# A change to a kernel

A Trainium2 kernel in Tile. Each change is traced through the code before it is run; then its result is given, and at the end why.

## The inputs

From the reference program:

~~~python
D_MODEL = 1024
BATCH = 1
SEQ = 256
DEPTH = 1
N_HEADS_ATT = 8
HEAD_DIM_ATT = 64
ATT_WIDTH = N_HEADS_ATT * HEAD_DIM_ATT
MOBA_BLOCK = 256
MOBA_TOPK = 3
MOBA_QCHUNK = 16
N_HEADS_RW = 8
HEAD_DIM_RW = 64
RW_WIDTH = N_HEADS_RW * HEAD_DIM_RW
DECAY_LORA = 64
ICLR_LORA = 64
VMIX_LORA = 32
RW_SHIFT_WIDTH = 3 * RW_WIDTH + DECAY_LORA + ICLR_LORA
IN_WIDTHS = (ATT_WIDTH, ATT_WIDTH, ATT_WIDTH, ATT_WIDTH, RW_SHIFT_WIDTH, RW_WIDTH, D_MODEL, D_MODEL)
D_IN = 4 * ATT_WIDTH + RW_SHIFT_WIDTH + RW_WIDTH + 2 * D_MODEL
RMS_EPS = 1e-6
GN_EPS = 64e-5
L2_EPS = 1e-12
NEG_INF = -1e30
kernel_name = "hybrid_moba_rwkv7_gated_block"
_drawn_inputs = setup_inputs
def setup_inputs(seed: int = 0) -> dict:
    key = jax.random.key(seed)
    ks = jax.random.split(key, 24)
    f32 = jnp.float32
    L, D, Lv = DEPTH, D_MODEL, DEPTH - 1
    def nrm(k, shape, scale):
        return jax.random.normal(k, shape, f32) * scale
    return {
        "x": nrm(ks[0], (BATCH, SEQ, D), 1.0),
        "norm_pre": 1.0 + nrm(ks[1], (L, D), 0.05),
        "norm_post": 1.0 + nrm(ks[2], (L, D), 0.05),
        "w_in": nrm(ks[3], (L, D, D_IN), D ** -0.5),
        "rw_mu": jax.random.uniform(ks[4], (L, RW_SHIFT_WIDTH), f32, 0.0, 1.0),
        "rw_w0": jax.random.uniform(ks[5], (L, RW_WIDTH), f32, -6.0, 0.5),
        "rw_w_up": nrm(ks[6], (L, DECAY_LORA, RW_WIDTH), 0.1 * DECAY_LORA ** -0.5),
        "rw_a0": nrm(ks[7], (L, RW_WIDTH), 0.5),
        "rw_a_up": nrm(ks[8], (L, ICLR_LORA, RW_WIDTH), 0.5 * ICLR_LORA ** -0.5),
        "rw_k_k": 0.85 + nrm(ks[9], (L, RW_WIDTH), 0.05),
        "rw_k_a": 1.0 + nrm(ks[10], (L, RW_WIDTH), 0.05),
        "rw_r_k": nrm(ks[11], (L, RW_WIDTH), 0.1),
        "rw_ln_g": 1.0 + nrm(ks[12], (L, RW_WIDTH), 0.05),
        "rw_ln_b": nrm(ks[13], (L, RW_WIDTH), 0.02),
        "rw_vmix_down": nrm(ks[14], (Lv, D, VMIX_LORA), D ** -0.5),
        "rw_vmix_mu": jax.random.uniform(ks[15], (Lv, VMIX_LORA), f32, 0.0, 1.0),
        "rw_vmix_up": nrm(ks[16], (Lv, VMIX_LORA, RW_WIDTH), 0.5 * VMIX_LORA ** -0.5),
        "rw_vmix0": nrm(ks[17], (Lv, RW_WIDTH), 0.5),
        "w_up_att": nrm(ks[18], (L, ATT_WIDTH, D), ATT_WIDTH ** -0.5),
        "w_up_rw": nrm(ks[19], (L, RW_WIDTH, D), RW_WIDTH ** -0.5),
        "w_out": nrm(ks[20], (L, D, D), D ** -0.5),
    }
def setup_inputs(seed=0):
    import zlib
    import numpy as np
    out = dict(_drawn_inputs(seed))
    spreads = {}
    factors = {'rw_w_up': 8.0, 'rw_ln_b': 4.428}
    for name, (base, spread) in spreads.items():
        noise = np.random.default_rng([zlib.crc32(name.encode()), seed]).standard_normal(out[name].shape)
        drawn = base * np.exp(spread * noise) if base else spread * noise
        out[name] = __import__('jax').numpy.asarray(drawn.astype(out[name].dtype))
    for name, factor in factors.items():
        out[name] = (out[name] * factor).astype(out[name].dtype)
    return out
~~~

## The kernel

This version passes the check below.

~~~python
from contextlib import ExitStack
import concourse.bass as bass
import concourse.tile as tile
from concourse import mybir
from concourse.masks import make_identity
from concourse._compat import with_exitstack
F32 = mybir.dt.float32
F32R = mybir.dt.float32r
I32 = mybir.dt.int32
AF = mybir.ActivationFunctionType
ALU = mybir.AluOpType
PSUM = bass.MemoryType.PSUM
DRAM = bass.MemoryType.DRAM
P = 128
T = 256
D = 1024
KD = D // P
NP = 4
C = 64
NCH = T // C
DECAY_SCALE = 0.6065306597126334
RMS_EPS = 1e-6
GN_EPS = 64e-5
BIG = 1e33
DMA_SLOTS, SUB_STEPS = 3, 2
LOOKAHEAD = 3
PV_NPRE, PV_MU, PV_W0, PV_A0, PV_KK, PV_KA, PV_RK, PV_LNG, PV_LNB = 0, 8, 21, 25, 29, 33, 37, 41, 45
PV_N = 49
@with_exitstack
def block_kernel(ctx: ExitStack, tc: tile.TileContext, x, wp, pv, lora, npost, out, dbg=None):
    nc = tc.nc
    const = ctx.enter_context(tc.tile_pool(name="const", bufs=1))
    wraw_p = ctx.enter_context(tc.tile_pool(name="wraw", bufs=4))
    whi_p = ctx.enter_context(tc.tile_pool(name="whi", bufs=3))
    wlo_p = ctx.enter_context(tc.tile_pool(name="wlo", bufs=3))
    tmp = ctx.enter_context(tc.tile_pool(name="tmp", bufs=2))
    ps_mm = ctx.enter_context(tc.tile_pool(name="ps_mm", bufs=3, space=PSUM))
    ps_sm = ctx.enter_context(tc.tile_pool(name="ps_sm", bufs=5, space=PSUM))
    dram = ctx.enter_context(tc.tile_pool(name="dscratch", bufs=1, space=DRAM))
    def mmps():
        return ps_mm.tile([P, 512], F32, name="mmps")
    def smps():
        return ps_sm.tile([P, 512], F32, name="smps")
    def ct(shape, name, dt=F32):
        return const.tile(shape, dt, name=name)
    def tt(shape, name, dt=F32, bufs=None):
        return tmp.tile(shape, dt, name=name, **({} if bufs is None else {"bufs": bufs}))
    def tg():
        return tmp.tile([P, T], F32, name="gen", bufs=10)
    def p4(ps):
        return ps[:, 0:NP * C].rearrange("p (q n) -> p q n", q=NP)
    nc.scalar.preload_act_table_set("sqrt_and_others")
    xt = [tt([P, D], "slot") for _ in range(2)]
    for i in range(2):
        nc.sync.dma_start(out=xt[i], in_=x[i * P:(i + 1) * P, :])
    pvt = ct([P, PV_N], "pvt")
    nc.scalar.dma_start(out=pvt, in_=pv)
    lor = ct([P, 512], "lor")
    def pvc(off, j):
        return pvt[:, off + j:off + j + 1]
    ident = ct([P, P], "ident")
    make_identity(nc, ident)
    eps_rms = ct([P, 1], "eps_rms")
    nc.gpsimd.memset(eps_rms, RMS_EPS)
    eps_gn = ct([P, 1], "eps_gn")
    nc.gpsimd.memset(eps_gn, GN_EPS)
    onesb = ct([P, P], "onesb")
    nc.gpsimd.memset(onesb, 0.0)
    nc.gpsimd.memset(onesb[0:64, 0:64], 1.0)
    nc.gpsimd.memset(onesb[64:128, 64:128], 1.0)
    cent = ct([P, 64], "cent")
    for h in range(2):
        nc.gpsimd.tensor_scalar(out=cent[64 * h:64 * h + 64, :], in0=ident[64 * h:64 * h + 64, 64 * h:64 * h + 64],
                                scalar1=1.0, scalar2=-1.0 / 64, op0=ALU.mult, op1=ALU.add)
    msk = ct([P, P], "msk")
    nc.gpsimd.memset(msk, 1.0)
    for h in range(2):
        nc.gpsimd.affine_select(out=msk[64 * h:64 * h + 64, 0:64], in_=msk[64 * h:64 * h + 64, 0:64], pattern=[[1, 64]],
                                compare_op=ALU.is_gt, fill=0.0, base=0, channel_multiplier=-1)
        nc.gpsimd.affine_select(out=msk[64 * h:64 * h + 64, 64:128], in_=msk[64 * h:64 * h + 64, 64:128], pattern=[[1, 64]],
                                compare_op=ALU.is_ge, fill=0.0, base=0, channel_multiplier=-1)
    rst = ct([P, T], "rst")
    nc.gpsimd.memset(rst, 1.0)
    nc.gpsimd.memset(rst.rearrange("p (c t) -> p c t", c=NCH)[:, :, 0:1], 0.0)
    dist = ct([P, T], "dist")
    nc.gpsimd.iota(dist, pattern=[[-1, T]], base=P, channel_multiplier=1, allow_small_or_imprecise_dtypes=True)
    nc.gpsimd.affine_select(out=dist, in_=dist, pattern=[[-1, T]], compare_op=ALU.is_ge, fill=BIG, base=P, channel_multiplier=1)
    qsc = ct([P, NP], "qsc")
    for h in range(8):
        nc.gpsimd.memset(qsc[64 * (h % 2):64 * (h % 2) + 64, h // 2:h // 2 + 1], -0.125 * 2.0 ** (h + 1))
    omu = ct([P, 13], "omu")
    nc.vector.tensor_scalar(out=omu, in0=pvt[:, PV_MU:PV_MU + 13], scalar1=-1.0, scalar2=1.0, op0=ALU.mult, op1=ALU.add)
    oka = ct([P, 4], "oka")
    nc.vector.tensor_scalar(out=oka, in0=pvt[:, PV_KA:PV_KA + 4], scalar1=-1.0, scalar2=1.0, op0=ALU.mult, op1=ALU.add)
    ready = []
    issued = [0]
    last_split = []
    def split_tiles(b):
        if b >= wp.shape[0] - 4:
            return last_split.pop(0)
        return whi_p.tile([P, 1024], F32R, name="whi"), wlo_p.tile([P, 1024], F32R, name="wlo")
    def wblock():
        while len(ready) < LOOKAHEAD and issued[0] < wp.shape[0]:
            raw = wraw_p.tile([P, 1024], F32, name="wraw")
            nc.sync.dma_start(out=raw, in_=wp[issued[0]])
            issued[0] += 1
            hi, lo = split_tiles(issued[0] - 1)
            n = 4 if issued[0] == 1 else 1
            for q in range(n):
                qs = slice(q * 1024 // n, (q + 1) * 1024 // n)
                nc.scalar.copy(out=hi[:, qs], in_=raw[:, qs])
                nc.vector.tensor_tensor(out=lo[:, qs], in0=raw[:, qs], in1=hi[:, qs], op=ALU.subtract)
            ready.append((hi, lo))
        return ready.pop(0)
    def mm3(o, lh, ll, rh, rl, first, last):
        nc.tensor.matmul(out=o, lhsT=lh, rhs=rh, start=first, stop=False)
        nc.tensor.matmul(out=o, lhsT=lh, rhs=rl, start=False, stop=False)
        nc.tensor.matmul(out=o, lhsT=ll, rhs=rh, start=False, stop=last)
    hh = ct([P, KD, T], "hh", F32R)
    hl = ct([P, KD, T], "hl", F32R)
    ss = ct([P, 4], "ss")
    rs = ct([P, 2], "rs")
    sq = [tt([P, NCH, P], "ar").rearrange("p a b -> p (a b)") for _ in range(2)]
    for i in range(2):
        nc.scalar.activation(out=sq[0], in_=xt[i][:, 0:512], func=AF.Square, accum_out=ss[:, 2 * i:2 * i + 1])
        nc.vector.scalar_tensor_tensor(out=sq[1], in0=xt[i][:, 512:D], scalar=1.0, in1=xt[i][:, 512:D], op0=ALU.mult, op1=ALU.mult,
                                       accum_out=ss[:, 2 * i + 1:2 * i + 2])
        nc.vector.tensor_tensor(out=rs[:, i:i + 1], in0=ss[:, 2 * i:2 * i + 1], in1=ss[:, 2 * i + 1:2 * i + 2], op=ALU.add)
        nc.scalar.activation(out=rs[:, i:i + 1], in_=rs[:, i:i + 1], func=AF.Sqrt, scale=1.0 / D, bias=eps_rms)
        nc.vector.reciprocal(out=rs[:, i:i + 1], in_=rs[:, i:i + 1])
    for j in range(0, KD, 2):
        cs_ = slice(j * P, (j + 2) * P)
        nc.scalar.activation(out=xt[0][:, cs_], in_=xt[0][:, cs_], func=AF.Copy if False else AF.Identity, scale=rs[:, 0:1])
        nc.vector.tensor_scalar(out=xt[1][:, cs_], in0=xt[1][:, cs_], scalar1=rs[:, 1:2], scalar2=None, op0=ALU.mult)
        for jj in (j, j + 1):
            ps = smps()
            for i in range(2):
                nc.tensor.transpose(out=ps[:, i * P:(i + 1) * P], in_=xt[i][:, jj * P:(jj + 1) * P], identity=ident)
            nc.scalar.activation(out=hh[:, jj, :], in_=ps[:, 0:T], func=AF.Identity, scale=pvc(PV_NPRE, jj))
            nc.vector.scalar_tensor_tensor(out=hl[:, jj, :], in0=ps[:, 0:T], scalar=pvc(PV_NPRE, jj), in1=hh[:, jj, :],
                                           op0=ALU.mult, op1=ALU.subtract)
    nc.scalar.dma_start(out=lor, in_=lora)
    def proj_tile():
        hi, lo = wblock()
        ps = mmps()
        for k in range(KD):
            mm3(ps[:, 0:T], hi[:, k * P:(k + 1) * P], lo[:, k * P:(k + 1) * P], hh[:, k, :], hl[:, k, :], k == 0, k == KD - 1)
        return ps[:, 0:T]
    def shift(ps, m, dst):
        nc.scalar.activation(out=dst, in_=ps, func=AF.Identity, scale=omu[:, m:m + 1])
        nc.vector.scalar_tensor_tensor(out=dst[:, 1:T], in0=ps[:, 0:T - 1], scalar=pvc(PV_MU, m), in1=dst[:, 1:T],
                                       op0=ALU.mult, op1=ALU.add)
    ARE = ct([P, NP, NCH, P], "ARE")
    ARO = ct([P, NP, NCH, P], "ARO")
    SCE = ct([P, NP, NCH, P], "SCE")
    SCO = ct([P, NP, NCH, P], "SCO")
    BK = ct([P, NP, NCH, 3 * C], "BK")
    BKt = ct([P, 3, 2, NP, C], "BKt")
    SVE = ct([P, NCH, NP, C], "SVE")
    SVO = ct([P, NCH, NP, C], "SVO")
    UVE = ct([P, NCH, NP, C], "UVE")
    UVO = ct([P, NCH, NP, C], "UVO")
    X64 = ct([P, NP, NCH, C], "X64")
    Gc = ct([P, NP, NCH, 1], "Gc")
    bonv = ct([P, NP, T], "bonv")
    gz = ct([P, NP, T], "gz")
    nc.gpsimd.memset(SVE[0:64, 0], 0.0)
    nc.gpsimd.memset(SVO[64:128, 0], 0.0)
    nc.gpsimd.memset(X64[32:64, :, :, 0:32], 0.0)
    nc.gpsimd.memset(X64[96:128, :, :, 0:32], 0.0)
    wda = ct([P, T], "wda")
    sgs, aas = [], []
    def c4(ap):
        return ap.rearrange("p (c t) -> p c t", c=NCH)
    def lora_phase():
        ps = proj_tile()
        shift(ps, 12, wda)
        nc.scalar.activation(out=wda[0:64, :], in_=wda[0:64, :], func=AF.Tanh)
        for p in range(NP):
            pl = smps()
            nc.tensor.matmul(out=pl[:, 0:T], lhsT=lor[0:64, p * P:(p + 1) * P], rhs=wda[0:64, :], start=True, stop=True)
            sg = tt([P, T], "sg", bufs=4)
            nc.scalar.activation(out=sg, in_=pl[:, 0:T], func=AF.Sigmoid, bias=pvc(PV_W0, p))
            pa = smps()
            nc.tensor.matmul(out=pa[:, 0:T], lhsT=lor[64:128, p * P:(p + 1) * P], rhs=wda[64:128, :], start=True, stop=True)
            aa = tt([P, T], "aa", bufs=4)
            nc.scalar.activation(out=aa, in_=pa[:, 0:T], func=AF.Sigmoid, bias=pvc(PV_A0, p))
            sgs.append(sg)
            aas.append(aa)
    ks, rs_, vs = [None] * NP, [None] * NP, [None] * NP
    def k_phase(p):
        ps = proj_tile()
        k = tt([P, T], "k")
        shift(ps, 4 + p, k)
        ks[p] = k
    def r_phase(p):
        ps = proj_tile()
        r = tt([P, T], "r")
        shift(ps, p, r)
        rs_[p] = r
    def v_phase(p):
        ps = proj_tile()
        v = tt([P, T], "v")
        shift(ps, 8 + p, v)
        vs[p] = v
    def pair_phase(p):
        cs = tg()
        nc.vector.tensor_tensor_scan(out=cs, data0=rst, data1=sgs[p], initial=0.0, op0=ALU.mult, op1=ALU.add)
        Gl = tt([P, NCH, C + 1], "Gl")
        nc.gpsimd.memset(Gl[:, :, 0:1], 1.0)
        nc.scalar.activation(out=Gl[:, :, 1:C + 1], in_=c4(cs), func=AF.Exp, scale=-DECAY_SCALE)
        nc.gpsimd.tensor_copy(out=Gc[:, p], in_=Gl[:, :, C:C + 1])
        gi = tg()
        nc.scalar.activation(out=gi, in_=cs, func=AF.Exp, scale=DECAY_SCALE)
        yield
        k2 = tg()
        nc.scalar.activation(out=k2, in_=ks[p], func=AF.Square, scale=pvc(PV_KK, p))
        pn = smps()
        nc.tensor.matmul(out=pn[:, 0:T], lhsT=onesb, rhs=k2, start=True, stop=True)
        rn = tg()
        nc.vector.tensor_scalar(out=rn, in0=pn[:, 0:T], scalar1=1e-24, scalar2=None, op0=ALU.max)
        nc.vector.reciprocal(out=rn, in_=rn)
        kap = tg()
        nc.scalar.activation(out=kap, in_=ks[p], func=AF.Identity, scale=pvc(PV_KK, p))
        km = tg()
        nc.scalar.activation(out=km, in_=aas[p], func=AF.Identity, scale=pvc(PV_KA, p), bias=oka[:, p:p + 1])
        nc.vector.tensor_tensor(out=km, in0=km, in1=ks[p], op=ALU.mult)
        yield
        ar = tt([P, NCH, P], "ar")
        nc.vector.scalar_tensor_tensor(out=ar[:, :, 0:C], in0=c4(kap), scalar=-1.0, in1=Gl[:, :, 0:C], op0=ALU.mult, op1=ALU.mult)
        nc.vector.tensor_tensor(out=ar[:, :, C:2 * C], in0=c4(rs_[p]), in1=Gl[:, :, 1:C + 1], op=ALU.mult)
        nc.sync.dma_start(out=ARE[0:64, p], in_=ar[0:64])
        nc.sync.dma_start(out=ARO[64:128, p], in_=ar[64:128])
        yield
        nc.vector.tensor_tensor(out=BK[:, p, :, C:2 * C], in0=c4(km), in1=c4(gi), op=ALU.mult)
        nc.vector.tensor_tensor(out=kap, in0=kap, in1=aas[p], op=ALU.mult)
        nc.vector.tensor_tensor(out=gi, in0=gi, in1=rn, op=ALU.mult)
        nc.vector.tensor_tensor(out=BK[:, p, :, 0:C], in0=c4(kap), in1=c4(gi), op=ALU.mult)
        nc.sync.dma_start(out=BK[64:128, p, :, 2 * C:3 * C], in_=BK[64:128, p, :, 0:C])
        yield
        rk = tg()
        nc.vector.scalar_tensor_tensor(out=rk, in0=rs_[p], scalar=pvc(PV_RK, p), in1=km, op0=ALU.mult, op1=ALU.mult)
        pb = smps()
        nc.tensor.matmul(out=pb[:, 0:T], lhsT=onesb, rhs=rk, start=True, stop=True)
        nc.vector.tensor_tensor(out=bonv[:, p, :], in0=pb[:, 0:T], in1=vs[p], op=ALU.mult)
        yield
        pvv = smps().rearrange("p (c n) -> p c n", c=8)
        for c in range(NCH):
            nc.tensor.matmul(out=pvv[64:128, c, :], lhsT=vs[p][0:64, c * C:(c + 1) * C], rhs=cent[0:64, :], start=True, stop=True)
            nc.tensor.matmul(out=pvv[0:64, c, :], lhsT=vs[p][64:128, c * C:(c + 1) * C], rhs=cent[64:128, :], start=True, stop=True)
        for sl, a, b in ((slice(64, 128), SVE, UVE), (slice(0, 64), SVO, UVO)):
            nc.scalar.copy(out=a[sl, :, p, :], in_=pvv[sl, 0:NCH, :])
            nc.sync.dma_start(out=b[sl, :, p, :], in_=a[sl, :, p, :])
        yield
        for h, kd, sct in ((0, ARE, SCE), (1, ARO, SCO)):
            bs = slice(64 * h, 64 * h + 64)
            kr = slice(64 - 64 * h, 128 - 64 * h)
            sc = smps().rearrange("p (c n) -> p c n", c=NCH)
            for c in range(NCH):
                nc.tensor.matmul(out=sc[:, c, :], lhsT=BK[bs, p, c, C * h:C * h + P], rhs=ar[bs, c, :], start=True, stop=True)
            nc.vector.tensor_tensor(out=sct[:, p], in0=sc, in1=msk.unsqueeze(1).broadcast_to([P, NCH, P]), op=ALU.mult)
            nc.sync.dma_start(out=kd[kr, p], in_=sct[kr, p])
            yield
    def bkt_phase(c):
        for h in range(2):
            sl = slice(64 * h, 64 * h + 64)
            ps = p4(smps())
            for p in range(NP):
                nc.tensor.transpose(out=ps[:, p, :], in_=BK[sl, p, c, C * h:C * h + P], identity=ident[sl, sl])
            nc.scalar.copy(out=BKt[:, c, h], in_=ps)
    def inverse_phase():
        dn = dram.tile([64, 32, 32], F32, name="dn")
        dx = dram.tile([64, 32, 32], F32, name="dx")
        dt_ = dram.tile([64, 32, 32], F32, name="dt")
        for q in range(4):
            o = 32 * (q % 2)
            nc.sync.dma_start(out=dn[16 * q:16 * q + 16].rearrange("b s t -> s b t"),
                              in_=[SCE, SCO][q // 2][32 * q:32 * q + 32, :, :, o:o + 32].rearrange("s p c t -> s (p c) t"))
        fl = tt([P, 32, 32], "slot")[0:64]
        nc.sync.dma_start(out=fl, in_=dn)
        tb = tt([P, 32, 32], "slot")[0:64]
        nc.gpsimd.memset(tb, 0.0)
        nc.gpsimd.memset(tb.rearrange("b s t -> b (s t)")[:, 0:1024:33], 1.0)
        for c in range(DMA_SLOTS):
            if c < NCH - 1:
                bkt_phase(c)
            yield
        for s in range(31):
            n = 31 - s
            pr = tg()[0:64, 0:n * (s + 1)].rearrange("b (t j) -> b t j", j=s + 1)
            nc.vector.tensor_tensor(out=pr, in0=fl[:, s, s + 1:32].unsqueeze(2).broadcast_to([64, n, s + 1]),
                                    in1=tb[:, s, 0:s + 1].unsqueeze(1).broadcast_to([64, n, s + 1]), op=ALU.mult)
            nc.vector.tensor_tensor(out=tb[:, s + 1:32, 0:s + 1], in0=tb[:, s + 1:32, 0:s + 1], in1=pr, op=ALU.add)
            if s % SUB_STEPS == SUB_STEPS - 1:
                yield
        xb = tt([P, 32, 32], "slot")[0:64]
        nc.scalar.copy(out=xb, in_=tb.rearrange("b t j -> b j t"))
        nc.scalar.dma_start(out=dx, in_=xb)
        nc.scalar.dma_start(out=dt_, in_=tb)
        for q in range(4):
            o = 32 * (q % 2)
            nc.scalar.dma_start(out=X64[32 * q:32 * q + 32, :, :, o:o + 32].rearrange("s p c t -> s (p c) t"),
                                in_=dx[16 * q:16 * q + 16].rearrange("b s t -> s b t"))
            if q % 2 == 0:
                nc.scalar.dma_start(out=X64[32 * q:32 * q + 32, :, :, 32:64].rearrange("s p c t -> s (p c) t"),
                                    in_=dt_[16 * q:16 * q + 16].rearrange("b s t -> s b t"))
        for _ in range(DMA_SLOTS):
            yield
        yps = smps().rearrange("p (q c n) -> p q c n", q=NP, c=NCH)
        for p in range(NP):
            for c in range(NCH):
                for r0 in (0, 64):
                    nc.tensor.matmul(out=yps[r0 + 32:r0 + 64, p, c, :], lhsT=[SCE, SCO][r0 // 64][r0:r0 + 32, p, c, 32:64], rhs=X64[r0:r0 + 32, p, c, 32:64],
                                     start=True, stop=True)
        ysb = tt([P, NP, NCH, 32], "ysb", bufs=1)
        nc.scalar.copy(out=ysb[32:64], in_=yps[32:64])
        nc.vector.tensor_copy(out=ysb[96:128], in_=yps[96:128])
        yield
        xps = smps().rearrange("p (q c n) -> p q c n", q=NP, c=NCH)
        for p in range(NP):
            for c in range(NCH):
                for r0 in (0, 64):
                    nc.tensor.matmul(out=xps[r0:r0 + 32, p, c, :], lhsT=ysb[r0 + 32:r0 + 64, p, c, :],
                                     rhs=X64[r0 + 32:r0 + 64, p, c, 32:64], start=True, stop=True)
        nc.scalar.copy(out=X64[0:32, :, :, 32:64], in_=xps[0:32])
        nc.vector.tensor_copy(out=X64[64:96, :, :, 32:64], in_=xps[64:96])
        yield
    EV = (slice(0, 64), ARE, SVE, UVE, SCE)
    OD = (slice(64, 128), ARO, SVO, UVO, SCO)
    def chunk_phase(c):
        w = p4(smps())
        for p in range(NP):
            for fs, AR, SV, UV, SC in (EV, OD):
                nc.tensor.matmul(out=w[fs, p, :], lhsT=AR[:, p, c, 0:C], rhs=SV[:, c, p, :], start=True, stop=True)
        wsb = p4(tg())
        nc.scalar.copy(out=wsb, in_=w)
        yield
        u = p4(smps())
        for p in range(NP):
            for fs, AR, SV, UV, SC in (EV, OD):
                nc.tensor.matmul(out=u[fs, p, :], lhsT=X64[fs, p, c, :], rhs=wsb[fs, p, :], start=True, stop=True)
        nc.scalar.copy(out=UVE[0:64, c], in_=u[0:64])
        nc.vector.tensor_copy(out=UVO[64:128, c], in_=u[64:128])
        yield
        if c < NCH - 1:
            s = p4(smps())
            for p in range(NP):
                for h, (fs, AR, SV, UV, SC) in enumerate((EV, OD)):
                    nc.tensor.matmul(out=s[fs, p, :], lhsT=BKt[:, c, h, p, :], rhs=UV[:, c, p, :], start=True, stop=True)
            for fs, AR, SV, UV, SC in (EV, OD):
                gc = Gc[fs, :, c, :].broadcast_to([64, NP, C])
                dst = SV[fs, c + 1]
                nc.vector.tensor_tensor(out=dst, in0=s[fs], in1=SV[fs, c], op=ALU.add)
                nc.vector.tensor_tensor(out=dst, in0=dst, in1=gc, op=ALU.mult)
        o = p4(smps())
        for p in range(NP):
            for fs, AR, SV, UV, SC in (EV, OD):
                nc.tensor.matmul(out=o[fs, p, :], lhsT=SV[:, c, p, :], rhs=AR[:, p, c, C:2 * C], start=True, stop=False)
                nc.tensor.matmul(out=o[fs, p, :], lhsT=UV[fs, c, p, :], rhs=SC[fs, p, c, C:2 * C], start=False, stop=True)
        osb, o2 = p4(tg()), p4(tg())
        nc.scalar.activation(out=o2, in_=o, func=AF.Square)
        nc.scalar.copy(out=osb, in_=o)
        tails.append((c, osb, o2))
        yield
    tails = []
    def norm_chunk(c, osb, o2):
        ts = slice(c * C, (c + 1) * C)
        vps = p4(smps())
        nc.tensor.matmul(out=vps, lhsT=onesb, rhs=o2, start=True, stop=True)
        rv = o2
        nc.scalar.activation(out=rv, in_=vps, func=AF.Sqrt, scale=1.0 / 64, bias=eps_gn)
        nc.vector.reciprocal(out=rv, in_=rv)
        nc.vector.tensor_tensor(out=osb, in0=osb, in1=rv, op=ALU.mult)
        nc.vector.tensor_tensor(out=osb, in0=osb, in1=gz[:, :, ts], op=ALU.mult)
        nc.vector.tensor_tensor(out=osb, in0=osb, in1=bonv[:, :, ts], op=ALU.add)
        split(osb, yb[0][:, :, ts], yb[1][:, :, ts])
    def norm_phase():
        while tails:
            norm_chunk(*tails.pop(0))
            yield
    qT = ct([P, NP, T], "qT")
    kT = ct([P, NP, T], "kT")
    vtk = ct([P, 2, 512], "vtk")
    yah = ct([P, NP, T], "yah", F32R)
    yal = ct([P, NP, T], "yal", F32R)
    def av_phase():
        pa = [mmps(), mmps()]
        for b in range(4):
            hi, lo = wblock()
            for i in range(2):
                for kk in range(2):
                    k = 2 * b + kk
                    ts = slice(i * P, (i + 1) * P)
                    wsl = slice(kk * 512, (kk + 1) * 512)
                    mm = [(hh, hi), (hl, hi), (hh, lo)]
                    for n, (a, w) in enumerate(mm):
                        nc.tensor.matmul(out=pa[i], lhsT=a[:, k, ts], rhs=w[:, wsl], start=(k == 0 and n == 0), stop=(k == KD - 1 and n == 2))
            if b < 3:
                yield
        for i in range(2):
            nc.scalar.copy(out=vtk[:, i, :], in_=pa[i])
        yield
    att_o = {}
    lgs, pts = {}, {}
    def att_scores(h):
        p, sl = h // 2, slice(64 * (h % 2), 64 * (h % 2) + 64)
        s = smps()
        nc.tensor.matmul(out=s[:, 0:P], lhsT=qT[sl, p, 0:P], rhs=kT[sl, p, 0:P], start=True, stop=True)
        nc.tensor.matmul(out=s[:, P:P + T], lhsT=qT[sl, p, P:T], rhs=kT[sl, p, :], start=True, stop=True)
        lg = tt([P, 384], "lg")
        mn = tt([P, 2], "mn", bufs=3)
        nc.vector.tensor_tensor_reduce(out=lg[:, 0:P], in0=s[:, 0:P], in1=dist[:, P:T], scale=1.0, scalar=3e38,
                                       op0=ALU.add, op1=ALU.min, accum_out=mn[:, 0:1])
        nc.vector.tensor_tensor_reduce(out=lg[:, P:P + T], in0=s[:, P:P + T], in1=dist, scale=1.0, scalar=3e38,
                                       op0=ALU.add, op1=ALU.min, accum_out=mn[:, 1:2])
        sl_ = 2.0 ** -(h + 1)
        nc.gpsimd.tensor_scalar(out=mn, in0=mn, scalar1=sl_, scalar2=None, op0=ALU.mult)
        l = tt([P, 2], "l", bufs=3)
        nc.scalar.activation(out=lg[:, 0:P], in_=lg[:, 0:P], func=AF.Exp, scale=-sl_, bias=mn[:, 0:1], accum_out=l[:, 0:1])
        nc.scalar.activation(out=lg[:, P:P + T], in_=lg[:, P:P + T], func=AF.Exp, scale=-sl_, bias=mn[:, 1:2], accum_out=l[:, 1:2])
        nc.vector.reciprocal(out=l, in_=l)
        nc.vector.tensor_scalar(out=lg[:, 0:P], in0=lg[:, 0:P], scalar1=l[:, 0:1], scalar2=None, op0=ALU.mult)
        nc.vector.tensor_scalar(out=lg[:, P:P + T], in0=lg[:, P:P + T], scalar1=l[:, 1:2], scalar2=None, op0=ALU.mult)
        lgs[h] = lg
    def att_transpose(h):
        tp = smps()
        for b in range(3):
            nc.tensor.transpose(out=tp[:, b * P:(b + 1) * P], in_=lgs[h][:, b * P:(b + 1) * P], identity=ident)
        pts[h] = tt([P, 384], "pt")
        nc.scalar.copy(out=pts[h], in_=tp[:, 0:384])
    def att_values(h):
        p, sl = h // 2, slice(64 * (h % 2), 64 * (h % 2) + 64)
        pt = pts[h]
        if h % 2 == 0:
            att_o[p] = smps()
        o = att_o[p]
        nc.tensor.matmul(out=o[sl, 0:T], lhsT=vtk[:, 0, h * 64:(h + 1) * 64], rhs=pt[:, 0:T], start=True, stop=False)
        nc.tensor.matmul(out=o[sl, P:T], lhsT=vtk[:, 1, h * 64:(h + 1) * 64], rhs=pt[:, T:384], start=False, stop=True)
        if h % 2 == 1:
            att_o[p] = tt([P, T], "sg", bufs=4)
            nc.scalar.copy(out=att_o[p], in_=o[:, 0:T])
    def att_phase():
        for h in range(10):
            if h < 8:
                att_scores(h)
            if 1 <= h < 9:
                att_transpose(h - 1)
            if h >= 2:
                att_values(h - 2)
            yield
    def silu(ps, sg):
        nc.scalar.activation(out=sg, in_=ps, func=AF.Sigmoid)
        nc.vector.tensor_tensor(out=sg, in0=ps, in1=sg, op=ALU.mult)
        return sg
    def split(src, hi, lo):
        nc.scalar.copy(out=hi, in_=src)
        nc.vector.tensor_tensor(out=lo, in0=src, in1=hi, op=ALU.subtract)
    uac = []
    yb, us = [], []
    def gate(dst):
        nc.scalar.activation(out=dst, in_=proj_tile(), func=AF.Sigmoid)
    def up_pair(j0, yh, yl, done):
        hi, lo = wblock()
        for j in range(2):
            ps = mmps()[:, 0:T]
            for k in range(NP):
                ws = slice((j * NP + k) * P, (j * NP + k + 1) * P)
                mm3(ps, hi[:, ws], lo[:, ws], yh[:, k, :], yl[:, k, :], k == 0, k == NP - 1)
            done(j0 + j, ps)
    def ua(j):
        return uac[j // NP][:, j % NP, :]
    grw = []
    def up_att_done(j, ps):
        nc.vector.tensor_tensor(out=ua(j), in0=ps, in1=ua(j), op=ALU.mult)
    def up_rw_done(j, ps):
        g = grw[0][:, j, :]
        nc.vector.tensor_tensor(out=g, in0=ps, in1=g, op=ALU.mult)
        nc.vector.tensor_tensor(out=g, in0=g, in1=ua(j), op=ALU.add)
        split(g, us[0][:, j, :], us[1][:, j, :])
    class Lane:
        def __init__(self):
            self.gens = []
        def step(self):
            n = 0
            while self.gens:
                g, rate = self.gens[0]
                if n >= rate:
                    return
                try:
                    next(g)
                    n += 1
                except StopIteration:
                    self.gens.pop(0)
        def drain(self):
            while self.gens:
                self.step()
    rw, att = Lane(), Lane()
    def main():
        lora_phase()
        yield
        for p in range(NP):
            k_phase(p)
            yield
            r_phase(p)
            yield
            v_phase(p)
            rw.gens.append((pair_phase(p), 2))
            yield
        rw.gens += [(inverse_phase(), 1)] + [(chunk_phase(c), 1) for c in range(NCH)] + [(norm_phase(), 1)]
        yield from av_phase()
        for p in range(NP):
            ps = proj_tile()
            nc.scalar.activation(out=qT[:, p, :], in_=ps, func=AF.Identity, scale=qsc[:, p:p + 1])
            yield
            ps = proj_tile()
            nc.scalar.copy(out=kT[:, p, :], in_=ps)
            if p == 0:
                att.gens.append((att_phase(), 1))
            yield
        for p in range(NP):
            at = att_o[p]
            nc.vector.tensor_tensor(out=at, in0=at, in1=silu(proj_tile(), tg()), op=ALU.mult)
            split(at, yah[:, p, :], yal[:, p, :])
            yield
        for p in range(NP):
            z = silu(proj_tile(), tg())
            nc.scalar.activation(out=gz[:, p, :], in_=z, func=AF.Identity, scale=pvc(PV_LNG, p))
            nc.vector.scalar_tensor_tensor(out=bonv[:, p, :], in0=bonv[:, p, :], scalar=pvc(PV_LNB, p), in1=z, op0=ALU.add, op1=ALU.mult)
            yield
        att.drain()
        yb.extend([tt([P, NP, T], "slot", F32R) for _ in range(2)])
        uac.extend([ct([P, NP, T], "qT"), ct([P, NP, T], "kT")])
        for j in range(0, KD, 2):
            for n in range(2):
                gate(ua(j + n))
                yield
            up_pair(j, yah, yal, up_att_done)
            yield
        grw.append(ct([P, 3, NCH, T], "BK").rearrange("p a c t -> p (a c) t"))
        for j in range(KD):
            gate(grw[0][:, j, :])
            yield
        rw.drain()
        us.extend([ct([P, KD, T], "ARE", F32R), ct([P, KD, T], "ARO", F32R)])
        for j in range(0, KD, 2):
            up_pair(j, yb[0], yb[1], up_rw_done)
            yield
    for _ in main():
        for lane in (rw, att):
            lane.step()
    uh, ul = us
    res = [ct([P, D], "SVE"), ct([P, D], "SVO")]
    for i in range(2):
        nc.sync.dma_start(out=res[i], in_=x[i * P:(i + 1) * P, :])
    npo = ct([P, D], "X64")
    nc.gpsimd.dma_start(out=npo, in_=npost.partition_broadcast(P))
    yall = ct([P, 2, D], "SCE")
    lt = [ct([P, 2, D], n, F32R) for n in ("hh", "hl", "SCO")] + [ct([P, 1, D], n, F32R) for n in ("qT", "kT")]
    last_split.extend([(lt[0][:, 0], lt[2][:, 0]), (lt[0][:, 1], lt[2][:, 1]), (lt[1][:, 0], lt[3][:, 0]), (lt[1][:, 1], lt[4][:, 0])])
    sso = ct([P, 2, 3], "sso")
    def out_mm(ps, b, hi, lo, i, c0, n):
        ts = slice(i * P, (i + 1) * P)
        for kk in range(2):
            k = 2 * b + kk
            wsl = slice(kk * 512 + c0, kk * 512 + c0 + n)
            for m, (a, w) in enumerate([(uh, hi), (ul, hi), (uh, lo)]):
                nc.tensor.matmul(out=ps, lhsT=a[:, k, ts], rhs=w[:, wsl], start=(k == 0 and m == 0), stop=(k == KD - 1 and m == 2))
    def collect(ps, i, c0, n, s):
        junk = tt([P, 512], "ar")[:, 0:n]
        nc.scalar.activation(out=junk, in_=ps, func=AF.Square, accum_out=sso[:, i, s:s + 1])
        nc.vector.tensor_tensor(out=yall[:, i, c0:c0 + n], in0=ps, in1=npo[:, c0:c0 + n], op=ALU.mult)
    def finish(i, parts):
        r = tt([P, 1], "rfin")
        nc.vector.tensor_reduce(out=r, in_=sso[:, i, 0:parts], op=ALU.add, axis=mybir.AxisListType.X)
        nc.scalar.activation(out=r, in_=r, func=AF.Sqrt, scale=1.0 / D, bias=eps_rms)
        nc.vector.reciprocal(out=r, in_=r)
        for n in range(2):
            cs_ = slice(n * 512, (n + 1) * 512)
            nc.vector.scalar_tensor_tensor(out=yall[:, i, cs_], in0=yall[:, i, cs_], scalar=r, in1=res[i][:, cs_], op0=ALU.mult, op1=ALU.add)
            (nc.sync if n == 0 else nc.scalar).dma_start(out=out[i * P:(i + 1) * P, cs_], in_=yall[:, i, cs_])
    py = [mmps(), mmps()]
    for b in range(4):
        hi, lo = wblock()
        for i in range(2):
            out_mm(py[i], b, hi, lo, i, 0, 512)
    for i in range(2):
        collect(py[i], i, 0, 512, 0)
    blocks = [wblock() for _ in range(4)]
    ps = mmps()
    for b in range(4):
        out_mm(ps, b, *blocks[b], 0, 0, 512)
    collect(ps, 0, 512, 512, 1)
    finish(0, 2)
    for q in range(2):
        ps = mmps()[:, 0:T]
        for b in range(4):
            out_mm(ps, b, *blocks[b], 1, q * T, T)
        collect(ps, 1, 512 + q * T, T, 1 + q)
    finish(1, 3)
    if dbg is not None:
        dbg(nc, locals())
def pack(inputs):
    import numpy as np
    a = {k: np.asarray(v) for k, v in inputs.items()}
    w = a["w_in"][0].reshape(KD, P, -1)
    feat = lambda c0: w[:, :, c0:c0 + P].transpose(1, 0, 2).reshape(P, 1024)
    wide = lambda m, c0, b: m[2 * b:2 * b + 2, :, c0:c0 + 512].transpose(1, 0, 2).reshape(P, 1024)
    blocks = [feat(2048 + 1536)]
    for p in range(NP):
        for c0 in (2048 + 512, 2048, 2048 + 1024):
            blocks.append(feat(c0 + p * P))
    blocks += [wide(w, 1024, b) for b in range(4)]
    for p in range(NP):
        for c0 in (0, 512):
            blocks.append(feat(c0 + p * P))
    for c0 in (1536, 3712):
        for p in range(NP):
            blocks.append(feat(c0 + p * P))
    ups = []
    for n in ("w_up_att", "w_up_rw"):
        u = a[n][0].reshape(NP, P, KD, P)
        ups.append([u[:, :, j:j + 2].transpose(1, 2, 0, 3).reshape(P, 1024) for j in range(0, KD, 2)])
    for j in range(0, KD, 2):
        blocks += [feat(4224 + (j + n) * P) for n in range(2)]
        blocks.append(ups[0][j // 2])
    blocks += [feat(5248 + j * P) for j in range(KD)] + ups[1]
    wo = a["w_out"][0].reshape(KD, P, D)
    blocks += [wide(wo, n * 512, b) for n in range(2) for b in range(4)]
    wp = np.stack(blocks)
    cols = [a[n][0].reshape(-1, P) for n in ("norm_pre", "rw_mu", "rw_w0", "rw_a0", "rw_k_k", "rw_k_a", "rw_r_k", "rw_ln_g", "rw_ln_b")]
    pv = np.concatenate(cols, axis=0).T
    return {
        "x": a["x"][0],
        "wp": wp,
        "pv": np.ascontiguousarray(pv),
        "lora": np.concatenate([a["rw_w_up"][0], a["rw_a_up"][0]], axis=0),
        "npost": a["norm_post"][0],
    }
def kernel(**inputs):
    import concourse.bacc as _bacc
    from concourse.bass_utils import run_bass_kernel_spmd as _run
    nc = _bacc.Bacc("TRN2", target_bir_lowering=False, num_devices=1)
    arrays, args = {}, []
    for name, a in pack(inputs).items():
        arrays[f"in_{name}_dram"] = a
        args.append(nc.dram_tensor(f"in_{name}_dram", a.shape, mybir.dt.from_np(a.dtype), kind="ExternalInput").ap())
    out = nc.dram_tensor("out_0_dram", (T, D), F32, kind="ExternalOutput").ap()
    with tile.TileContext(nc) as tc:
        block_kernel(tc, *args, out)
    r = _run(nc, [arrays], core_ids=[0])
    return r.results[0]["out_0_dram"].reshape(1, T, D)
~~~

## The check

Each version is built for the chip and then run in the instruction-level simulator with its race detector on. The run must end, and the outputs must be finite and agree with the reference within bounds. A version can fail by a data race, a semaphore race, a deadlock, NaN or inf, wrong values, a read of memory that it has not written, or a refusal by the build. The simulator fills memory that was never written with NaN and refuses most reads of bytes that still belong to an earlier tile. Tile gives a tile its slot at its first write; tiles of one tag take their slots in the order in which the code first writes them, while other ready work may be reordered; a deadlock over slots is found when the kernel is built.

## Change 1, to the kernel above

~~~diff
--- before.py
+++ after.py
@@ -22,7 +22,7 @@
 RMS_EPS = 1e-6
 GN_EPS = 64e-5
 BIG = 1e33
-DMA_SLOTS, SUB_STEPS = 3, 2
+DMA_SLOTS, SUB_STEPS = 2, 3
 LOOKAHEAD = 3
 PV_NPRE, PV_MU, PV_W0, PV_A0, PV_KK, PV_KA, PV_RK, PV_LNG, PV_LNB = 0, 8, 21, 25, 29, 33, 37, 41, 45
 PV_N = 49
@@ -504,7 +504,7 @@
             r_phase(p)
             yield
             v_phase(p)
-            rw.gens.append((pair_phase(p), 2))
+            rw.gens.append((pair_phase(p), 3))
             yield
         rw.gens += [(inverse_phase(), 1)] + [(chunk_phase(c), 1) for c in range(NCH)] + [(norm_phase(), 1)]
         yield from av_phase()
~~~

### Trace

1. Hunk 1 swaps `DMA_SLOTS, SUB_STEPS` from 3, 2 to 2, 3. These drive three loops in `inverse_phase`: `for c in range(DMA_SLOTS)` (which calls `bkt_phase(c)`, touching BK, BKt and an smps bank), the yield test inside the 31 substitution steps, and `for _ in range(DMA_SLOTS): yield`. Hunk 2 raises the rate of `pair_phase(p)` from 2 to 3. It moves where the code of each pair is traced, so tags k, r, v, gen, ar, Gl, sg and smps are touched in a different order.

2. Hunk 1, last loop: `for _ in range(DMA_SLOTS): yield` has an empty body. Two yields instead of three only move later code earlier. The X64 loads and their readers remain ordered by Tile's tracking of accesses. Closed.

3. Hunk 1, substitution: the arithmetic for s = 0, 15 and 30 does not use SUB_STEPS. Only `if s % SUB_STEPS == SUB_STEPS - 1: yield` does, now true at s = 2, 5, ..., 29, ten times instead of fifteen. No row is skipped, so the values are unchanged.

4. Hunk 1, first loop: is it only a wait loop? Its body is `if c < NCH - 1: bkt_phase(c)`, with NCH = 4. Before, c = 0, 1, 2 all satisfied c < 3. Now c = 0 calls `bkt_phase(0)`, c = 1 calls `bkt_phase(1)`, and the loop ends. `bkt_phase(2)` is not called here.

5. Is BKt[:, 2] written elsewhere? The tile is `ct([P, 3, 2, NP, C], "BKt")`. Its only writer is `nc.scalar.copy(out=BKt[:, c, h], in_=ps)` inside `bkt_phase`, and the only call of `bkt_phase` is the one in step 4. No memset covers BKt, and no other `ct` uses that tag. Index 2 (2 x 4 x 64 fp32 = 2048 bytes per partition) has no writer.

6. Who reads it? In `chunk_phase`, `if c < NCH - 1` admits c = 0, 1, 2, with `lhsT=BKt[:, c, h, p, :]`. Chunk 0 reads index 0, written. Chunk 1 reads index 1, written. Chunk 2 reads index 2 for p = 0..3 and h = 0, 1: eight matmuls over bytes nobody wrote. Chunk 3 skips the block. All four chunk generators are appended to `rw.gens`, and `rw.drain()` runs whatever is left, so chunk 2 is always traced.

7. The consequence of that read: s goes into SV[fs, 3] by the add and the multiply by gc, and chunk 3 then reads SV in both w and o. With a NaN fill, the last 64 tokens would be NaN downstream. The unwritten read is the earlier event; the NaN follows from it.

8. Hunk 2: `pair_phase` has eight yields. At rate 3, pair 0 gets 3 at the yield of `v_phase(0)`, 6 by `k_phase(1)`, and ends at `r_phase(1)`. Its inputs ks[0], rs_[0], vs[0], sgs[0] and aas[0] exist before the append. Tag k has two slots; `k_phase(2)` reuses pair 0's after its readers are traced. Pair 3 gets 3, 6, then its end at the second yield of `av_phase`. Closed.

9. Could the faster lane reach `norm_chunk` before `yb` is filled? Inverse has 2 + 10 + 2 + 1 + 1 = 16 yields, the four chunks 12. Counting from the third yield of `av_phase`, norm starts on lane step 29. Main spends 2 + 8 + 4 + 4 = 18 yields up to `yb.extend`. 29 is after 18, so `yb[0]` exists, and gz and the final bonv are already written. Closed.

10. Slots: do the kept tails exhaust gen (10)? Four chunks keep osb and o2, eight tiles; chunk 3's wsb makes at most nine. The silu tiles are traced by step 18, while chunk 0's osb comes on step 19. Tag slot: fl, tb, xb, then yb0 and yb1, whose first writes come in norm, after xb and the DMAs that read tb and xb. No cycle.

11. Weighing: the yield counts and the pair rate close. The loop bound that looks like a wait count also decides how many chunks of BKt are transposed, and chunk 2's state update has lost its operand on every schedule. The first fault met is a read of SBUF never written, BKt[:, 2], ahead of any NaN in the output. The forecast is failure by that read, with NaN as the nearest alternative.

Verdict before the run: it reads memory that it has not written, or goes out of bounds (chance of passing: 2 in 100).

### Result

The version read memory that it had not written, or went out of bounds.

~~~text
RuntimeError: Attempt to read data for sbuf tensor BKt_199 (id: 32) accessed memory that's uninitialized
~~~

## Trying a fix

Steps 4 to 6 found this: the unwritten bytes of `BKt_199` are index 2 of `BKt`. A repair must call `bkt_phase` `NCH - 1` times; to keep the change as well, this one keeps two yields there. Mending the loop keeps both constants; the other `DMA_SLOTS` loop only yields and needs no mending.

~~~diff
--- before.py
+++ after.py
@@ -282,8 +282,8 @@
         nc.gpsimd.memset(tb, 0.0)
         nc.gpsimd.memset(tb.rearrange("b s t -> b (s t)")[:, 0:1024:33], 1.0)
-        for c in range(DMA_SLOTS):
-            if c < NCH - 1:
-                bkt_phase(c)
-            yield
+        for c in range(NCH - 1):
+            bkt_phase(c)
+            if c < DMA_SLOTS:
+                yield
         for s in range(31):
             n = 31 - s
~~~

The loop now calls `bkt_phase` for 0, 1 and 2 and yields twice, so every index of `BKt` is written before the chunks are traced. The third call precedes the first substitution step and copies each `smps` bank out at once, so no bank is held. `BK` is complete by then. The inverse still has 16 yields, so norm still starts on step 29, after `yb.extend`. The remaining risk is a slot cycle that the patch brings in, or a race that the first fault hid, which looks small. Chance of passing: 91 in 100.

The patched version passed the check.

The pass confirms that the patch cures the fault with both constants and the rate of 3 kept; the patched version was not run on a chip. Neither hunk was tested alone. What is given up is small: `bkt_phase(2)` shares a lane step with the first substitution steps, and a `DMA_SLOTS` above 3 would no longer add yields in that loop.

## Why change 1 failed

The rule that decides the case, no read before a write, comes from the check and the message. The first kernel was protected by its `DMA_SLOTS` of 3, which happened to equal `NCH - 1`.

A chip would be harmed too (not run): the failing code never computes this operand, so leftover SBUF bytes would enter `SV[fs, 3]` and the output of the last 64 tokens.

The trace in hindsight. The forecast of failure was right, and steps 4 to 6 decided it. Recounted: ten yields against fifteen in the substitution, eight in `pair_phase`, 16 in `inverse_phase`, norm on lane step 29, eight matmuls and 2048 bytes. The NaN of step 7 was not observed, because the read stopped the simulator first. Rate 3, closed in step 8, stands in the patched version, which passed. That version also keeps the yield counts behind steps 9 and 10, so its pass agrees with both directly.

To carry over. When a change retunes a constant that looks like a wait or yield count, read the body of every loop it bounds, and check that the trips still write every index that later code reads, whatever bounds that code.
